# A change to a kernel

A Trainium2 kernel in raw Bass. Each change is traced through the code before it is run; then its result is given, and at the end why.

## The inputs

From the reference program:

~~~python
D_MODEL = 1024
BATCH = 1
SEQ = 1024
DEPTH = 1
MEM_LEN = 256
RWKV_HEAD_DIM = 64
RWKV_WIDTH = D_MODEL // 2
RWKV_HEADS = RWKV_WIDTH // RWKV_HEAD_DIM
DECAY_LORA = 64
ICLR_LORA = 64
GATE_LORA = 160
RWKV_IN = 3 * RWKV_WIDTH + DECAY_LORA + ICLR_LORA + GATE_LORA
RWKV_GN_EPS = 64e-5
DIFF_HEAD_DIM = 64
DIFF_WIDTH = D_MODEL - RWKV_WIDTH
DIFF_HEADS = DIFF_WIDTH // (2 * DIFF_HEAD_DIM)
DIFF_IN = 3 * DIFF_WIDTH
MIX_IN = RWKV_IN + DIFF_IN
Q_BLOCK = 128
CROSS_HEADS = 4
CROSS_HEAD_DIM = D_MODEL // CROSS_HEADS
N_EXPERTS = 32
TOP_K = 4
D_FF_EXPERT = D_MODEL
SWIGLU_LIMIT = 7.0
SWIGLU_ALPHA = 1.702
MOE_BLOCK = 128
NORM_EPS = 1e-5
kernel_name = 'hymba_rwkv7_diffattn_moe_layer'
_drawn_inputs = setup_inputs
def setup_inputs(seed: int = 0) -> dict:
    key = jax.random.key(seed)
    ks = iter(jax.random.split(key, 48))
    f32 = jnp.float32
    L, D, E, F = DEPTH, D_MODEL, N_EXPERTS, D_FF_EXPERT
    C, d = RWKV_WIDTH, DIFF_HEAD_DIM
    def normal(shape, scale):
        return scale * jax.random.normal(next(ks), shape, f32)
    def gain(shape):
        return 1.0 + 0.02 * jax.random.normal(next(ks), shape, f32)
    def uniform(shape, lo, hi):
        return jax.random.uniform(next(ks), shape, f32, lo, hi)
    return {
        'x': normal((BATCH, SEQ, D), 1.0),
        'mem': normal((BATCH, MEM_LEN, D), 1.0),
        'norm_mix_g': gain((L, D)),
        'w_in': normal((L, D, MIX_IN), D ** -0.5),
        'shift_mu': uniform((L, RWKV_IN), 0.0, 1.0),
        'w0': uniform((L, C), -4.0, 1.0),
        'w_decay_up': normal((L, DECAY_LORA, C), 0.5 * DECAY_LORA ** -0.5),
        'a0': normal((L, C), 0.1),
        'w_iclr_up': normal((L, ICLR_LORA, C), ICLR_LORA ** -0.5),
        'w_gate_up': normal((L, GATE_LORA, C), GATE_LORA ** -0.5),
        'k_k': 0.85 + normal((L, C), 0.02),
        'k_a': gain((L, C)),
        'r_k': normal((L, RWKV_HEADS, RWKV_HEAD_DIM), 0.1),
        'lnx_g': gain((L, C)),
        'lnx_b': normal((L, C), 0.01),
        'lambda_q1': normal((L, d), 0.1),
        'lambda_k1': normal((L, d), 0.1),
        'lambda_q2': normal((L, d), 0.1),
        'lambda_k2': normal((L, d), 0.1),
        'subln_g': gain((L, 2 * d)),
        'w_out': normal((L, D, D), D ** -0.5),
        'norm_cross_g': gain((L, D)),
        'norm_mem_g': gain((L, D)),
        'w_cq': normal((L, D, D), D ** -0.5),
        'w_ckv': normal((L, D, 2 * D), D ** -0.5),
        'w_co': normal((L, D, D), D ** -0.5),
        'norm_ffn_g': gain((L, D)),
        'w_router': normal((L, D, E), D ** -0.5),
        'b_router': normal((L, E), 0.01),
        'w1': normal((L, E, D, 2 * F), D ** -0.5),
        'b1': normal((L, E, 2 * F), 0.01),
        'w2': normal((L, E, F, D), F ** -0.5),
        'b2': normal((L, E, D), 0.01),
        'norm_final_g': gain((D,)),
    }
def setup_inputs(seed=0):
    import zlib
    import numpy as np
    out = dict(_drawn_inputs(seed))
    spreads = {}
    factors = {'k_k': 3.499,
     'lnx_b': 6.765,
     'norm_cross_g': 6.26,
     'norm_mem_g': 4.999,
     'b1': 44.927,
     'b2': 51.434,
     'norm_final_g': 8.076,
     'norm_ffn_g': 5.462,
     'b_router': 8.0}
    for name, (base, spread) in spreads.items():
        noise = np.random.default_rng([zlib.crc32(name.encode()), seed]).standard_normal(out[name].shape)
        drawn = base * np.exp(spread * noise) if base else spread * noise
        out[name] = __import__('jax').numpy.asarray(drawn.astype(out[name].dtype))
    for name, factor in factors.items():
        out[name] = (out[name] * factor).astype(out[name].dtype)
    return out
~~~

## The kernel

This version passes the check below. Parts that the changes do not touch are left out, as marked.

~~~python
from contextlib import ExitStack
import numpy as np
import concourse.bass as bass
from concourse import mybir
F32 = mybir.dt.float32
BF16 = mybir.dt.bfloat16
F32R = mybir.dt.float32r
I32 = mybir.dt.int32
U32 = mybir.dt.uint32
ALU = mybir.AluOpType
ACT = mybir.ActivationFunctionType
AX = mybir.AxisListType.X
P = 128
# ... lines 14 to 16 left out
    def __init__(self, sem, names, back=1):
        self.sem, self.names, self.start = sem, names, max(1, back * len(names))
# ... lines 19 to 21 left out
    def value(self, name, i=0):
        return i * len(self.names) + self.start + self.names.index(name) + 1
    def step(self, name):
        self.at %= len(self.names)
        assert self.names[self.at] == name, (self.names[self.at], name)
        self.at += 1
        return self.sem, 1
    def so_far(self, i=0):
        return i * len(self.names) + self.start + self.at
    def end(self, rounds=1):
        return rounds * len(self.names) + self.start
# ... lines 33 to 36 left out
    def sb(self, name, shape, dt=F32, side=None):
        return self.ctx.enter_context(self.nc.sbuf_tensor(f"{self.name}_{name}", shape, dt, side=side))
# ... lines 39 to 44 left out
    def steps(self, name, names, back=1):
        return Steps(self.sem(name), names, back)
# ... lines 47 to 51 left out
def scope(nc, ctx, name):
    return Scope(nc, ctx, name)
# ... lines 54 to 56 left out
    C.ident = S.sb("ident", [P, P])
# ... lines 58 to 70 left out
def project_channels(nc, name, w, high, low, results, raw, w_in, factors=None, mu=None, also=(), behind=()):
# ... lines 72 to 74 left out
        S = scope(nc, ctx, name)
        w_high = S.sb("w_high", [P, 2, 8, P], F32R)
        w_low = S.sb("w_low", [P, 2, 8, P], F32R)
# ... lines 78 to 85 left out
            empty, emptied = S.sb("empty", [P, T]), S.sem("emptied")
# ... lines 87 to 178 left out
        C.vector[name] = part
# ... lines 180 to 186 left out
    C.qk_scale = S.sb("qk_scale", [P, 2])
    C.cross_scale = S.sb("cross_scale", [P, 2])
    C.lam = S.sb("lam", [P, 1])
    return places
def front(nc, I, u, pieces, high, low, kv_rows, places, C, next_w, next_raw, next_in):
    D, TT = 1024, 8
# ... lines 193 to 198 left out
        S = scope(nc, ctx, "front")
        gains = S.sb("gains", [P, D])
        mem_gains = S.sb("mem_gains", [P, D])
        rows = S.sb("rows", [P, 2, D])
        junk = S.sb("junk", [P, D])
        stage = S.sb("stage", [P, 2, 512])
        w_high = S.sb("w_high", [P, 2, 8, 256], F32R)
        w_low = S.sb("w_low", [P, 2, 8, 256], F32R)
        sums, mean, root, rstd = (S.sb(n, [P, TT + 2]) for n in ("sums", "mean", "root", "rstd"))
# ... lines 208 to 220 left out
        pe_steps = S.steps("pe", ["mem0", "mem1"] + [n for m in range(8) for n in [f"kv{m}"] + [f"turn{t}" for t in turns_after.get(m, [])]] +
                           [f"value{t}" for t in range(TT)])
        act_steps = S.steps("act", ["mem_sum0", "mem_sum1", "mem_root", "mem0", "mem1"] + [f"sum{t}" for t in range(TT)] + ["root"] +
                            [n for m in range(8) for n in [f"kv{m}"] + ([f"split{m - 6}"] if m >= 6 else []) +
                             [f"high{t}" for t in turns_after.get(m, [])]] +
                            ["powers"] + [f"value{t}" for t in range(TT)])
        dve_steps = S.steps("dve", ["mem_mean", "mem_rstd", "mem_rows0", "mem_rows1", "mean", "rstd", "rows0", "rows1"] +
                            [n for t in range(TT) for n in ([f"split{t - 6}"] if t >= 6 else []) + [f"low{t}"] + ([f"rows{t + 2}"] if t + 2 < TT else [])] +
                            ["q_scale", "k_scale", "cross_scale", "product0", "product1", "sums", "difference", "lambda"])
# ... lines 230 to 306 left out
                def square(x, column, name):
                    act.wait_ge(act_steps.sem, act_steps.so_far())
                    act.activation(junk[:], x, ACT.Square, accum_out=sums[:, column:column + 1]).then_inc(*act_steps.step(name))
# ... lines 310 to 321 left out
                act.wait_ge(dve_steps.sem, dve_steps.value("mean"))
# ... lines 323 to 346 left out
                    dve.tensor_scalar(mean[:, part], sums[:, part], 1.0 / D, EPS, ALU.mult, ALU.add).then_inc(*dve_steps.step(prefix + "mean"))
# ... lines 348 to 394 left out
    H, T, B = 4, 1024, 8
# ... lines 396 to 405 left out
    gate = across[:, 0:4, :]
# ... lines 407 to 410 left out
    up_wa, up_g, root = bias[:, 0:512], bias[:, 512:1024], bias[0:32, 0:QUARTER]
# ... lines 412 to 416 left out
    corr, level, blocks, own = masks
    square = blocks
    with ExitStack() as ctx:
        S = scope(nc, ctx, "mixing")
        w_high = S.sb("w_high", [P, 2, 8, P], F32R)
        w_low = S.sb("w_low", [P, 2, 8, P], F32R)
# ... lines 423 to 426 left out
        gain = S.sb("gain", [P, 1])
        stat = S.sb("stat", [P, 3 * N])
        sums, mean, rstd = (stat[:, i * N:(i + 1) * N] for i in range(3))
# ... lines 430 to 465 left out
        masked = S.steps("masks", ["gather0", "ones", "gather1", "gather2", "zeros", "corr0", "corr1", "corr2", "corr3", "zero", "b0", "own0", "b1", "b2", "own1", "own2"] +
                         [f"l{l}_{w}" for l in range(4, 7) for w in ("one", "low", "high")] + ["spread0", "spread1", "spread2"])
# ... lines 468 to 513 left out
                pool.wait_ge(taken.sem, taken.value("square", N - 1))
# ... lines 515 to 598 left out
                    pe.wait_ge(weights_copied.sem, weights_copied.value("weights", n - 1))
# ... lines 600 to 606 left out
                    pe.wait_ge(weights_copied.sem, weights_copied.value("weights", n))
# ... lines 608 to 614 left out
                    pe.wait_ge(weights_copied.sem, weights_copied.value("weights", min(N - 1, 8 * h + 10)))
# ... lines 616 to 746 left out
                        act.wait_ge(normed.sem, normed.value("gain"))
# ... lines 748 to 892 left out
                    dve.wait_ge(taken.sem, taken.value("square", 8 * h + 7))
# ... lines 894 to 950 left out
                dve.wait_ge(act_keys.sem, act_keys.value("root"))
# ... lines 952 to 964 left out
def rwkv_keys(nc, u, a, kkn, root, spread, grow, C):
    with ExitStack() as ctx:
        S = scope(nc, ctx, "keys")
# ... lines 968 to 974 left out
        with nc.Block() as block:
# ... lines 976 to 999 left out
            def _(dve):
                dve.sem_inc(normal.sem, normal.start)
                dve.tensor_scalar(other[:], C.vector["k_a"], -1.0, 1.0, ALU.mult, ALU.add).then_inc(known, 1)
                for c in range(4):
                    dve.wait_ge(widened.sem, widened.value(f"wide{c}"))
                    dve.scalar_tensor_tensor(kkn[:, c, :], u[:, 4 + c, :], C.vector["k_k"][:, c:c + 1], wide[c][:],
                                             ALU.mult, ALU.mult).then_inc(*normal.step(f"kkn{c}"))
                for c in range(4):
                    dve.wait_ge(grown.sem, grown.value(f"grow{c}"))
# ... lines 1009 to 1015 stand in the diff
    HALF = M * M + M
    flat = nc.dram_tensor("lower_rows", [H * 2 * HALF], F32).ap()
    lower = flat.rearrange("(h s a) -> s h a", h=H, s=2)[:, :, 0:M * M].rearrange("s h (p c) -> s p h c", c=M)
# ... lines 1019 to 1029 stand in the diff
        prod, inv = (room[:, 9216 + 512 * j:9728 + 512 * j].rearrange("p (g n) -> p g n", g=H) for j in range(2))
        rhs = room[:, 10240:10752]
        invT = [more_room[:, 512 * j:512 * j + 512].rearrange("p (g n) -> p g n", g=H) for j in range(2)]
        part = [more_room[:, 1024 + 512 * j:1536 + 512 * j].rearrange("p (g n) -> p g n", g=H) for j in range(2)]
        centre, bonus = (last_room[:, 512 * j:512 * j + 512].rearrange("p (c n) -> p c n", c=CT) for j in range(2))
        ar = [room[:, 10752:11776].rearrange("p (c s w n) -> p c s w n", c=CT, s=2, w=2)] + [S.sb(f"ar{j}", [P, CT, 2, 2, M])[:] for j in range(2)]
        falling = S.sb("falling", [P, CT, 2, M + 1])
        state = room[:, 11776:12032]
        ends = S.sb("ends", [P, CT, 2 * NCH])
        block16 = [S.sb(f"block{j}", [GROUPS * H, SIDE, SIDE]) for j in range(2)]
        eye16 = S.sb("eye16", [GROUPS * H, SIDE, SIDE], BF16)
        small = S.sb("small", [GROUPS * H, SIDE, SIDE])
        outer = S.sb("outer", [GROUPS * H, 64])
        compact = S.sb("compact", [P, H, SIDE])
        mean, variance = S.sb("mean", [P, H]), S.sb("variance", [P, H])
# ... lines 1045 to 1048 left out
        R = S.ps("solving", [P, 2, 512])
# ... lines 1050 to 1065 stand in the diff
        lower_out, block_in, solved_out, compact_in = (S.sem(n) for n in ("lower_out", "block_in", "solved_out", "compact_in"))
        halves = [slice(0, M), slice(M, P)]
        heads = [(c, g) for c in range(CT) for g in range(2)]
# ... lines 1069 to 1080 left out
        with nc.Block() as block:
            @block.sync
            def _(sp):
# ... lines 1084 to 1113 left out
                sp.wait_ge(dve_steps.sem, dve_steps.value(f"bonus_{NCH - 1}"))
                sp.wait_ge(pe_steps.sem, pe_steps.value(f"turn_{NCH - 1}"))
                for c in range(2):
                    load_column_part(sp, next_w, next_raw, next_in, c, 256)
            @block.gpsimd
# ... lines 1119 to 1124 stand in the diff
                    pool.tensor_copy(levels[rows_, 0, :], level_mask[rows_, 0, rows_]).then_inc(*fitted.step(f"low{s}"))
# ... lines 1126 to 1161 left out
                for i in turns:
                    if of(i, 1):
                        parts(i + 1)
                    if of(i, 3):
# ... lines 1166 to 1175 stand in the diff
                        act.wait_ge(pe_steps.sem, pe_steps.value(f"y_{n - 1}"))
                    act.copy(rhs[halves[s], :].rearrange("p (g n) -> p g n", g=2), R[halves[s], :, 0:256]).then_inc(*act_steps.step(f"rhs{s}_{n}"))
                def solution(n, s):
                    act.wait_ge(pe_steps.sem, pe_steps.value(f"solve{s}_{n}"))
                    act.copy(rhs[halves[s], :].rearrange("p (g n) -> p g n", g=2), R[halves[s], :, 256:512]).then_inc(*act_steps.step(f"sol{s}_{n}"))
# ... lines 1181 to 1190 left out
                def result(n):
                    act.wait_ge(pe_steps.sem, pe_steps.value(f"y_{n}"))
                    act.copy(here(outputs, n).rearrange("p c (g n) -> p g c n", g=2),
                             Y[:, :, 0:256].rearrange("p g (c n) -> p g c n", n=M)).then_inc(*act_steps.step(f"y_{n}"))
# ... lines 1195 to 1203 left out
                def square(n):
                    act.wait_ge(dve_steps.sem, dve_steps.value(f"subtract_{n}"))
                    act.activation(here(kka, n), here(outputs, n), ACT.Square).then_inc(*act_steps.step(f"square_{n}"))
                def root(n):
                    act.wait_ge(dve_steps.sem, dve_steps.value(f"variance_{n}"))
                    act.activation(variance[:], variance[:], ACT.Sqrt).then_inc(*act_steps.step(f"root_{n}"))
                def gain(n):
                    act.wait_ge(pe_steps.sem, pe_steps.value(f"rows_{n}"))
                    for c in range(CT):
                        act.activation(here(kka, n)[:, c, :], X[:, 2, c * P:(c + 1) * P], ACT.Identity,
                                       bias=C.vector["lnx_b"][:, c:c + 1], scale=C.vector["lnx_g"][:, c:c + 1]).then_inc(*act_steps.step(f"col{c}_{n}"))
# ... lines 1215 to 1220 stand in the diff
                        gain(i - 2)
                    if of(i, 0):
                        solution(i, 0)
# ... lines 1224 to 1237 left out
                    if of(i, -1):
                        root(i - 1)
                    if of(i, 0):
                        result(i)
                    if of(i, 3):
# ... lines 1243 to 1248 stand in the diff
                dve.sem_inc(dve_steps.sem, dve_steps.start)
# ... lines 1250 to 1263 left out
                def advance(n, s):
# ... lines 1265 to 1285 left out
                def gated(n):
                    cols = here(kka, n)
                    dve.wait_ge(act_steps.sem, act_steps.value(f"col{CT - 1}_{n}"))
                    dve.tensor_tensor(cols, cols, here(fall, n), ALU.add).then_inc(*dve_steps.step(f"with_bonus_{n}"))
                    follows()
                    dve.tensor_tensor(here(gate, n), cols, here(gate, n), ALU.mult).then_inc(*dve_steps.step(f"gate_{n}"))
# ... lines 1292 to 1317 left out
                def deviation(n):
                    dve.wait_ge(act_steps.sem, act_steps.value(f"square_{n}"))
                    dve.tensor_reduce(variance[:].rearrange("p (c g) -> p c g", c=CT), grouped(here(kka, n)), AX,
                                      ALU.add).then_inc(*dve_steps.step(f"squares_{n}"))
                    follows()
                    dve.tensor_scalar(variance[:], variance[:], 1.0 / M, 64e-5, ALU.mult, ALU.add).then_inc(*dve_steps.step(f"variance_{n}"))
                def scaled(n):
                    dve.wait_ge(act_steps.sem, act_steps.value(f"root_{n}"))
                    dve.reciprocal(mean[:], variance[:]).then_inc(*dve_steps.step(f"rstd_{n}"))
                    follows()
                    dve.tensor_tensor(grouped(here(outputs, n)), grouped(here(outputs, n)), spread(mean[:]), ALU.mult).then_inc(*dve_steps.step(f"rows_{n}"))
# ... lines 1329 to 1340 left out
                dve.memset(state, 0.0).then_inc(*edges.step("state"))
                dve.tensor_tensor(ends[:].unsqueeze(3), whole[:, :, :, M - 1:M], whole[:, :, :, 31:32], ALU.subtract).then_inc(*edges.step("end"))
                dve.wait_ge(edges.sem, edges.so_far())
                dve.tensor_tensor(ends[:, :, 0:2 * NCH - 1].unsqueeze(3), ends[:, :, 0:2 * NCH - 1].unsqueeze(3), whole[:, :, 1:2 * NCH, 31:32],
# ... lines 1345 to 1350 stand in the diff
                        gated(i - 2)
                    if of(i, 0):
                        advance(i, 0)
# ... lines 1354 to 1373 left out
                    if of(i, 1):
# ... lines 1375 to 1380 stand in the diff
            def _(pe):
# ... lines 1382 to 1386 left out
                def of_state(n, s):
# ... lines 1388 to 1392 left out
                        pe.wait_ge(edges.sem, edges.value("state"))
# ... lines 1394 to 1401 left out
                def solve(n, s):
                    pe.wait_ge(act_steps.sem, act_steps.value(f"rhs{s}_{n}"))
                    pe.wait_ge(dve_steps.sem, dve_steps.value(f"t5_{n}"))
                    for c, g in heads:
                        ins = pe.matmul(R[halves[s], g, 256 + c * M:256 + c * M + M], invT[n % 2][halves[s], 4 * g + c, :], rhs[halves[s], at(c, g)],
                                        start=False, stop=True, skip_group_check=True)
                    ins.then_inc(*pe_steps.step(f"solve{s}_{n}"))
                def to_state(n, s):
                    pe.wait_ge(act_steps.sem, act_steps.value(f"sol{s}_{n}"))
                    if s == 0:
                        pe.wait_ge(act_steps.sem, act_steps.value(f"b_{n}"))
                    for c, g in heads:
                        ins = pe.matmul(Y[halves[g], s, 256 + c * M:256 + c * M + M], vkb[n % 2][halves[s], 2, cols(c, g)], rhs[halves[s], at(c, g)],
# ... lines 1415 to 1421 stand in the diff
                                            start=False, stop=True, skip_group_check=True)
                    ins.then_inc(*pe_steps.step(f"y_{n}"))
# ... lines 1424 to 1518 left out
                def turn_rows(n):
# ... lines 1520 to 1522 left out
                    else:
                        pe.wait_ge(act_steps.sem, act_steps.value(f"col{CT - 1}_{n - 1}"))
                    for c in range(CT):
# ... lines 1526 to 1531 stand in the diff
                        products(i + 2, "b", 0, kka)
                    if of(i, 0):
                        solve(i, 0)
# ... lines 1535 to 1555 left out
                    if of(i, 1):
# ... lines 1557 to 1559 left out
                        begin_state(i + 1)
# ... lines 1561 to 1574 stand in the diff
        sums, mean, root, rstd = (S.sb(n, [P, TT]) for n in ("sums", "mean", "root", "rstd"))
# ... lines 1576 to 1581 left out
            return f"c{c}_{t}"
# ... lines 1583 to 1592 stand in the diff
                             ([f"rest{s - 3}"] if 0 <= s - 3 < TT else []) +
                             ([f"rstd{s - 1}", f"rows{s - 1}"] if 0 <= s - 1 < TT else [])])
        with nc.Block() as block:
# ... lines 1596 to 1602 stand in the diff
                    sp.dma_start(x[:, t * D:(t + 1) * D], load[t * P:(t + 1) * P, :]).then_inc(x_in[t], 16)
                part(2)
                part(3)
                sp.wait_ge(dve_steps.sem, dve_steps.value(f"w{PARTS - 2}"))
                load_first_tiles(sp, next_w, next_raw, next_in)
            @block.scalar
            def _(act):
                act.sem_inc(act_steps.sem, act_steps.start)
                def weights_high(c):
# ... lines 1612 to 1621 stand in the diff
                    weights_high(c)
                for s in steps_of:
                    if 0 <= s - 1 < TT:
                        t = s - 1
                        act.wait_ge(dve_steps.sem, dve_steps.value(f"mean{t}"))
# ... lines 1627 to 1633 left out
                    if 0 <= s - 2 < TT:
                        t = s - 2
                        act.wait_ge(pe_steps.sem, pe_steps.value(f"turn{t}"))
                        to = high[:, :, t * P:(t + 1) * P]
# ... lines 1638 to 1640 left out
            def _(dve):
                dve.sem_inc(dve_steps.sem, dve_steps.start)
                def weights_low(c):
# ... lines 1644 to 1650 stand in the diff
                    dve.wait_ge(act_steps.sem, act_steps.value(f"high{t}"))
                    dve.tensor_tensor(low[:, :, now], lhs[:, :, now], high[:, :, now].bitcast(F32),
                                      ALU.subtract).then_inc(*dve_steps.step(f"low{t}"))
                def add(c, t):
                    dve.wait_ge(pe_steps.sem, pe_steps.value(cell(c, t)))
                    if c == 0:
# ... lines 1657 to 1664 stand in the diff
                for c in range(LAST):
                    for t in range(TT):
                        add(c, t)
                    if c + 2 < PARTS:
                        weights_low(c + 2)
                for s in steps_of:
# ... lines 1671 to 1676 left out
                    if 0 <= s - 3 < TT:
                        t = s - 3
                        now = slice(t * P, (t + 1) * P)
# ... lines 1680 to 1695 left out
            def _(pe):
                pe.sem_inc(pe_steps.sem, pe_steps.start)
# ... lines 1698 to 1714 stand in the diff
                        products(c, t)
# ... lines 1716 to 1729 left out
def cross_attention(nc, qT, kT, v, arrived, oT, C, next_w, next_raw, next_in):
    H, M = 4, 256
    with ExitStack() as ctx:
        S = scope(nc, ctx, "cross")
        prob = S.sb("prob", [P, 2, H * M])
        probT = S.sb("probT", [P, 2 * H, P])
        high = S.sb("high", [P, 2, H])
# ... lines 1737 to 1766 left out
                    pe.wait_ge(copied.sem, copied.value("weights", t - 1))
# ... lines 1768 to 1771 left out
                    pe.wait_ge(copied.sem, copied.value("weights", t))
# ... lines 1773 to 1836 left out
NE, TOPK, T_ALL = 32, 4, 1024
# ... lines 1838 to 1843 left out
SLOTS = 32 * 6
PITCH = T_ALL + 80
LISTED = -(-(NE * PITCH + SLOTS) // P) * P
ROWS = T_ALL + LISTED // P
# ... lines 1848 to 1857 left out
EARLY = [P, 6160]
def project_norm_route(nc, I, across, x, h_rows, sum_rows, floors, listed, filled, pieces, loaded, high, low, raw, w_in, R, C):
    D, T, COLS, TT = 1024, 1024, 256, 8
    PARTS = D // COLS
    LAST = PARTS - 1
    PAIRED = PARTS - 2
# ... lines 1864 to 1866 left out
        S = scope(nc, ctx, "w_co")
        w_high = S.sb("w_high", [P, 2, 8, COLS], F32R)
        w_low = S.sb("w_low", [P, 2, 8, COLS], F32R)
        rows = S.sb("rows", [P, 2, D])
# ... lines 1871 to 1877 left out
        sums, mean, root, rstd, total, lead = (S.sb(n, [P, TT]) for n in ("sums", "mean", "root", "rstd", "total", "lead"))
        weights = S.sb("weights", [P, 8, NE])
        base, number = (S.sb(n, [P, NE]) for n in ("base", "number"))
        room = S.sb("room", [P, NE])
# ... lines 1882 to 1885 left out
        before = S.sb("before", [P, TT + 1, NE])
# ... lines 1887 to 1889 left out
        place, spot = S.sb("place", [P, TT, NE]), S.sb("spot", [P, 2, TOPK, NE])
# ... lines 1891 to 1893 left out
        first = S.sb("first", [P, NE + 1])
        window, reach = (S.sb(n, [P, 1]) for n in ("window", "reach"))
        own, begun, hot, spilled = S.sb("own", [P, NE]), S.sb("begun", [P, NE + 1]), S.sb("hot", [P, NE]), S.sb("spilled", [P, NE])
# ... lines 1897 to 1912 left out
        order = [(c, t) for c in range(PAIRED) for t in range(TT)]
# ... lines 1914 to 1918 left out
        pe_steps = S.steps("pe", [n for c in range(PAIRED) for n in [cell(c, t) for t in range(TT)] + (["biases"] if c == 0 else [])] +
                           [n for s in steps_of for n in at(s, 0, f"c{PAIRED}_") + at(s, 1, f"c{LAST}_") +
                            at(s, 3, "turn") + at(s, 4, "logits") + at(s, 5, "rank")] +
                           ["count", "table"])
# ... lines 1923 to 1969 left out
                def weights_high(c):
                    act.wait_ge(w_in[c % 2], 16 * (c // 2 + 1))
                    if c >= 2:
                        act.wait_ge(pe_steps.sem, pe_steps.value(cell(c - 2, TT - 1)))
                        act.wait_ge(dve_steps.sem, dve_steps.value(f"w{c - 2}"))
                    act.copy(w_high[:, c % 2], raw[:, c % 2]).then_inc(*act_steps.step(f"w{c}"))
# ... lines 1976 to 2023 left out
                def weights_low(c):
                    dve.wait_ge(act_steps.sem, act_steps.value(f"w{c}"))
                    if c >= 2:
                        dve.wait_ge(pe_steps.sem, pe_steps.value(cell(c - 2, TT - 1)))
                    dve.tensor_tensor(w_low[:, c % 2], raw[:, c % 2], w_high[:, c % 2].bitcast(F32),
                                      ALU.subtract).then_inc(*dve_steps.step(f"w{c}"))
                def tile_low(t):
                    now = slice(t * P, (t + 1) * P)
                    dve.wait_ge(act_steps.sem, act_steps.value(f"high{t}"))
                    dve.tensor_tensor(low[:, :, now], across[:, :, now], high[:, :, now].bitcast(F32),
                                      ALU.subtract).then_inc(*dve_steps.step(f"low{t}"))
# ... lines 2035 to 2286 left out
def experts(nc, I, x_all, h_rows, sum_rows, floors, listed, filled, spare, raw, loaded, gains, gain_in, summed, out, R, C):
# ... lines 2288 to 2290 left out
    with ExitStack() as ctx:
# ... lines 2292 to 2343 left out
        with nc.Block() as block:
# ... lines 2345 to 2472 left out
                def square(t):
                    act.wait_ge(summed[t], 16)
                    act.wait_ge(act_norm.sem, act_norm.so_far())
                    act.activation(junk, tiles[t], ACT.Square, accum_out=stat[:, 0, t:t + 1]).then_inc(*act_norm.step(f"sum{t}"))
                def root(h):
                    act.wait_ge(dve_norm.sem, dve_norm.value(f"mean{h}"))
                    act.activation(stat[:, 2, 4 * h:4 * h + 4], stat[:, 1, 4 * h:4 * h + 4], ACT.Sqrt).then_inc(*act_norm.step(f"root{h}"))
# ... lines 2480 to 2556 left out
            def _(dve):
# ... lines 2558 to 2578 left out
                def weigh(k):
                    G = GROUPS_OF[k]
# ... lines 2581 to 2690 left out
                def turn_rows(n, r):
                    pe.wait_ge(act_y.sem, act_y.value(f"d{n}", r))
                    if n == 0:
                        pe.wait_ge(dve_hidden.sem, dve_hidden.value("lin1_3", r))
                    return pe.transpose(up[:, n // 4, n % 4 * P:(n % 4 + 1) * P], yT[:, n, 0:P], C.ident[:])
# ... lines 2696 to 2745 left out
def build(nc, I, out, stop=99):
    C = Constants()
    Scope.spent = []
    with ExitStack() as top:
        G = scope(nc, top, "g")
# ... lines 2751 to 2757 left out
        across = G.sb("across", [P, 8, 1024])
        yT, oT = across[:, 0:4, :], across[:, 4:8, :]
        w_in = I["w_in"][0]
# ... lines 2761 to 2763 left out
        w_out_in = [G.sem(f"w_out_in{j}") for j in range(2)]
        with ExitStack() as mix:
            M = scope(nc, mix, "m")
            masks = (M.sb("corr_mask", [P, 3, P], BF16), M.sb("level_mask", [P, 3, P], BF16), M.sb("head_blocks", [P, P]),
                     M.sb("own_group", [P, 8]))
            with ExitStack() as c:
                S = scope(nc, c, "h")
                high, low = S.sb("high", [P, 8, 1024], F32R), S.sb("low", [P, 8, 1024], F32R)
                qk_raw = across[:, 4:6, :].rearrange("p j (k n) -> p j k n", k=8)
                qk_in = [S.sem(f"qk_in{j}") for j in range(2)]
                front(nc, I, u, [across[:, 2 * n:2 * n + 2, :].rearrange("p a (b n) -> p (a b) n", n=256) for n in range(4)],
                      high, low, kv_rows, places, C, w_in[:, 1824:2848], qk_raw, qk_in)
                raw, both, bias = (M.sb(n, shape, side="right") for n, shape in
                                   (("raw", [P, 2, 8, P]), ("both", [P, 8192]), ("bias", [P, 1024])))
                mixing(nc, I, u, across, high, low, qk_raw, qk_in, raw, both, bias, masks, C)
# ... lines 2779 to 2791 stand in the diff
        W = scope(nc, top, "held")
        raw = held
        first_raw = raw[:, 0].rearrange("p k n -> p (k n)").rearrange("p (j k n) -> p j k n", j=2, k=8)
# ... lines 2795 to 2803 stand in the diff
            qT = S.sb("qT", [P, 8, 1024])
            arrived = S.sem("arrived")
            project_channels(nc, "cross_q", I["w_cq"][0], high, low, [qT[:, n, :] for n in range(8)], first_raw, q_in,
# ... lines 2807 to 2827 left out
        with ExitStack() as c:
            H = scope(nc, c, "w_co")
            high, low = H.sb("high", [P, 8, 1024], F32R), H.sb("low", [P, 8, 1024], F32R)
        pieces = G.sb("pieces", [P, 4, 8, 512])
        with ExitStack() as c:
            E = scope(nc, c, "early")
# ... lines 2834 to 2866 left out
~~~

## The check

Each version is built for the chip and then run in the instruction-level simulator with its race detector on. The run must end, and the outputs must be finite and agree with the reference within bounds. A version can fail by a data race, a semaphore race, a deadlock, NaN or inf, wrong values, a read of memory that it has not written, or a refusal by the build. The simulator fills memory that was never written with NaN and refuses most reads of bytes that still belong to an earlier tile.

## Change 1, to the kernel above

~~~diff
--- before.py
+++ after.py
@@ -1009,7 +1009,7 @@
                     dve.wait_ge(normal.sem, normal.value(f"kkn{c}"))
                     dve.tensor_tensor(a[:, c, :], a[:, c, :], kkn[:, c, :], ALU.mult).then_inc(*normal.step(f"kka{c}"))
                 dve.wait_ge(normal.sem, normal.end())
-def rwkv_chunks(nc, u, kka, kkn, fall, room, more_room, last_room, masks, gate, C, next_w, next_raw, next_in, behind):
+def rwkv_chunks(nc, u, kka, kkn, fall, room, more_room, last_room, masks, gate, C, next_w, next_raw, next_in, behind, next_lhs, next_parts):
     corr_mask, level_mask, blocks, own = masks
     NCH, H, CT, M = 8, 8, 4, 64
     SIDE, GROUPS = 16, 8
@@ -1019,11 +1019,11 @@
     diagonal = flat.rearrange("(b a) -> b a", b=H * GROUPS)[:, 0:SIDE * M].rearrange("b (j c) -> b j c", c=M)[:, :, 0:SIDE]
     solved = nc.dram_tensor("solved_rows", [H, P, SIDE], F32).ap()
     r, k, v, outputs = u[:, 0:4, :], u[:, 4:8, :], u[:, 8:12, :], u[:, 4:8, :]
-    turns = range(-3, NCH + 2)
+    turns = range(-3, NCH + 1)
     with ExitStack() as ctx:
         S = scope(nc, ctx, "chunk")
-        def names(*order):
-            return [f"{name}_{i + d}" for i in turns for name, d in order if 0 <= i + d < NCH]
+        def names(*order, last, final):
+            return [f"{name}_{i + d}" for i in turns for name, d in {NCH - 1: last, NCH: final}.get(i, order) if 0 <= i + d < NCH]
         corr = [room[:, 2048 * j:2048 * j + 2048].rearrange("p (g a w n) -> p g a w n", g=H, a=2, w=2) for j in range(3)]
         vkb = [room[:, 6144 + 1536 * j:7680 + 1536 * j].rearrange("p (a n) -> p a n", a=3) for j in range(2)]
         empty = room[:, 7680:8704]
@@ -1050,16 +1050,29 @@
         Y = S.ps("output", [P, 2, 512])
         pe_steps = S.steps("products", names(("rhs0", 0), ("b", 2), ("solve0", 0), ("k", 2), ("state0", 0), ("turn", 1), ("rhs1", 0), ("turn_b", 1), ("solve1", 0),
                                              ("bonus", 2), ("state1", 0), ("p4", 1), ("keyed", 1), ("y", 0), ("q4", 1), ("read", 1), ("p5", 1),
-                                             ("begun", 1), ("q5", 1), ("rows", -1)), back=0)
+                                             ("begun", 1), ("q5", 1), ("rows", -1),
+                                             last=(("rhs0", 0), ("solve0", 0), ("state0", 0), ("rhs1", 0), ("solve1", 0), ("rows", -1), ("y", 0)),
+                                             final=(("rows", -1),)), back=0)
         act_steps = S.steps("act", names(("rhs0", 0), ("col0", -2), ("col1", -2), ("col2", -2), ("col3", -2), ("sol0", 0), ("v", 1), ("rhs1", 0), ("k", 1),
                                          ("sol1", 0), ("b", 1), ("square", -1), ("prod4", 1), ("root", -1), ("y", 0),
-                                         ("exp_first", 3), ("exp_r", 3), ("exp_k", 3), ("prod5", 1)), back=0)
+                                         ("exp_first", 3), ("exp_r", 3), ("exp_k", 3), ("prod5", 1),
+                                         last=(("rhs0", 0), ("square", -1), *[(f"col{c}", -2) for c in range(CT)], ("sol0", 0), ("root", -1), ("rhs1", 0),
+                                               ("sol1", 0), *[(f"col{c}", -1) for c in range(CT)], ("y", 0)),
+                                         final=(("square", -1), ("root", -1), *[(f"col{c}", -1) for c in range(CT)])), back=0)
         dve_steps = S.steps("vector", names(("mask_b0", 2), ("mask_b1", 2), ("with_bonus", -2), ("gate", -2), ("add0", 0), ("state0", 0),
                                             ("mask_k0", 2), ("mask_k1", 2), ("inv", 1), ("invT", 1), ("sum", -1), ("mean", -1), ("subtract", -1),
                                             ("add1", 0), ("state1", 0), ("squares", -1), ("variance", -1), ("bonus", 2), ("centre", 3), ("rstd", -1), ("rows", -1),
-                                            ("s4", 1), ("t4", 1), ("b", 3), ("a", 3), ("t5", 1), ("k", 3), ("r", 3)), back=0)
+                                            ("s4", 1), ("t4", 1), ("b", 3), ("a", 3), ("t5", 1), ("k", 3), ("r", 3),
+                                            last=tuple((name, -1) for name in ("sum", "mean", "subtract", "squares", "variance")) +
+                                            (("with_bonus", -2), ("gate", -2), ("add0", 0), ("state0", 0), ("rstd", -1), ("rows", -1)),
+                                            final=tuple((name, -1) for name in ("sum", "mean", "subtract", "squares", "variance", "rstd", "rows")) +
+                                            (("with_bonus", -2), ("gate", -2), ("with_bonus", -1), ("gate", -1))), back=0)
         pool_steps = S.steps("pool", names(("part4", 1), ("part5", 1), ("rk0", 3), ("rk1", 3),
-                                           *[(f"{w}{j}", 2) for j in range(SIDE - 1) for w in (("outer", "row") if j else ("start",))]), back=0)
+                                           *[(f"{w}{j}", 2) for j in range(SIDE - 1) for w in (("outer", "row") if j else ("start",))],
+                                           last=(), final=()), back=0)
+        begun = S.steps("begun", ["weights", "tile"], back=0)
+        begun_rest = S.steps("begun_rest", ["weights", "tile"], back=0)
+        first_high, first_low, tile_high, tile_low = next_parts
         edges = S.steps("edges", ["state", "end", "next"], back=0)
         fitted = S.steps("fitted", [f"{w}{s}" for s in range(2) for w in ("strict", "inclusive", "low", "high", "own")], back=0)
         identity, emptied, factored = S.sem("identity"), S.sem("emptied"), S.sem("factored")
@@ -1119,6 +1132,7 @@
             def _(pool):
                 pool.sem_inc(pool_steps.sem, pool_steps.start)
                 pool.sem_inc(fitted.sem, fitted.start)
+                pool.sem_inc(begun_rest.sem, begun_rest.start)
                 for s, rows_ in enumerate(halves):
                     pool.tensor_copy(tri[rows_, 0, :], corr_mask[rows_, 1, rows_]).then_inc(*fitted.step(f"strict{s}"))
                     pool.tensor_copy(tri[rows_, 1, :], corr_mask[rows_, 0, rows_]).then_inc(*fitted.step(f"inclusive{s}"))
@@ -1166,10 +1180,24 @@
                         weigh(i + 3)
                     if of(i, 2):
                         solve_blocks(i + 2)
+                pool.wait_ge(begun.sem, begun.value("weights"))
+                pool.tensor_tensor(first_low, next_raw[:, 0], first_high.bitcast(F32), ALU.subtract).then_inc(begun_rest.sem, 1)
+                pool.wait_ge(begun.sem, begun.value("tile"))
+                pool.tensor_tensor(tile_low, next_lhs[:, :, 0:P], tile_high.bitcast(F32), ALU.subtract).then_inc(begun_rest.sem, 1)
                 pool.wait_ge(pool_steps.sem, pool_steps.end())
+                pool.wait_ge(begun_rest.sem, begun_rest.end())
             @block.scalar
             def _(act):
                 act.sem_inc(act_steps.sem, act_steps.start)
+                act.sem_inc(begun.sem, begun.start)
+                def first_weights():
+                    act.wait_ge(next_in[0], 16)
+                    act.wait_ge(dve_steps.sem, dve_steps.value(f"a_{NCH - 1}"))
+                    act.copy(first_high, next_raw[:, 0]).then_inc(*begun.step("weights"))
+                def first_tile():
+                    act.wait_ge(pe_steps.sem, pe_steps.value(f"y_{NCH - 2}"))
+                    act.wait_ge(dve_steps.sem, dve_steps.value("gate_0"))
+                    act.copy(tile_high, next_lhs[:, :, 0:P]).then_inc(*begun.step("tile"))
                 def right_side(n, s):
                     act.wait_ge(pe_steps.sem, pe_steps.value(f"rhs{s}_{n}"))
                     if n >= 1:
@@ -1215,6 +1243,8 @@
                 act.wait_ge(edges.sem, edges.value("next"))
                 act.activation(ends[:], ends[:], ACT.Exp, scale=-KAPPA).then_inc(factored, 1)
                 for i in turns:
+                    if i >= NCH - 1:
+                        continue
                     if of(i, 0):
                         right_side(i, 0)
                     if of(i, -2):
@@ -1243,6 +1273,21 @@
                         exponentials(i + 3)
                     if of(i, 1):
                         product(i + 1, 5)
+                last = NCH - 1
+                first_weights()
+                right_side(last, 0)
+                square(last - 1)
+                gain(last - 2)
+                solution(last, 0)
+                first_tile()
+                root(last - 1)
+                right_side(last, 1)
+                solution(last, 1)
+                gain(last - 1)
+                result(last)
+                square(last)
+                root(last)
+                gain(last)
                 act.wait_ge(act_steps.sem, act_steps.end())
             @block.vector
             def _(dve):
@@ -1345,6 +1390,8 @@
                                   ALU.add).then_inc(*edges.step("next"))
                 dve.memset(empty, 0.0).then_inc(emptied, 1)
                 for i in turns:
+                    if i >= NCH - 1:
+                        continue
                     if of(i, 2):
                         masked(i + 2, 0, "b")
                     if of(i, -2):
@@ -1375,6 +1422,17 @@
                         finished(i + 1)
                     if of(i, 3):
                         factors_k_r(i + 3)
+                last = NCH - 1
+                centred(last - 1)
+                deviation(last - 1)
+                gated(last - 2)
+                advance(last, 0)
+                scaled(last - 1)
+                centred(last)
+                deviation(last)
+                scaled(last)
+                gated(last - 1)
+                gated(last)
                 dve.wait_ge(emptied, 1)
                 dve.wait_ge(dve_steps.sem, dve_steps.end())
             @block.tensor
@@ -1415,7 +1473,10 @@
                                         start=False, stop=True, skip_group_check=True)
                     ins.then_inc(*pe_steps.step(f"state{s}_{n}"))
                 def result(n):
-                    pe.wait_ge(dve_steps.sem, dve_steps.value(f"add1_{n}"))
+                    if n < NCH - 1:
+                        pe.wait_ge(dve_steps.sem, dve_steps.value(f"add1_{n}"))
+                    else:
+                        pe.wait_ge(act_steps.sem, act_steps.value(f"sol1_{n}"))
                     for c, g in heads:
                         for s in range(2):
                             ins = pe.matmul(Y[halves[s], g, c * M:c * M + M], corr[n % 3][halves[s], 4 * g + c, 0, 1, :], rhs[halves[s], at(c, g)],
@@ -1526,6 +1587,8 @@
                         ins = pe.transpose(X[:, 2, c * P:(c + 1) * P], here(outputs, n)[:, c, :], C.ident[:])
                     ins.then_inc(*pe_steps.step(f"rows_{n}"))
                 for i in turns:
+                    if i >= NCH - 1:
+                        continue
                     if of(i, 0):
                         of_state(i, 0)
                     if of(i, 2):
@@ -1561,14 +1624,25 @@
                         second_product(i + 1, 5)
                     if of(i, -1):
                         turn_rows(i - 1)
-def project_and_norm(nc, name, lhs, w, x, gain, C, load, high, low, raw, w_in, next_w, next_raw, next_in):
+                last = NCH - 1
+                of_state(last, 0)
+                solve(last, 0)
+                to_state(last, 0)
+                of_state(last, 1)
+                solve(last, 1)
+                turn_rows(last - 1)
+                result(last)
+                turn_rows(last)
+def project_and_norm(nc, name, lhs, w, x, gain, C, load, high, low, raw, w_in, next_w, next_raw, next_in, begin_parts):
     D, T, COLS, TT = 1024, 1024, 256, 8
     PARTS = D // COLS
     LAST = PARTS - 1
     with ExitStack() as ctx:
         S = scope(nc, ctx, name)
-        w_high = S.sb("w_high", [P, 2, 8, COLS], F32R)
-        w_low = S.sb("w_low", [P, 2, 8, COLS], F32R)
+        first = begin_parts(S)
+        first_tile = first[2:4]
+        w_high = [first[0], S.sb("w_high", [P, 8, COLS], F32R)[:]]
+        w_low = [first[1], S.sb("w_low", [P, 8, COLS], F32R)[:]]
         gains = S.sb("gains", [P, D])
         rows = S.sb("rows", [P, 2, D])
         junk = S.sb("junk", [P, D])
@@ -1583,10 +1657,10 @@
         cells = [cell(c, t) for c in range(LAST) for t in range(TT)]
         pe_steps = S.steps("pe", cells + [n for s in steps_of for n in ([cell(LAST, s)] if s < TT else []) +
                                           ([f"turn{s - 2}"] if 0 <= s - 2 < TT else [])])
-        act_steps = S.steps("act", ["high0", "w0"] + [f"high{t}" for t in range(1, TT)] + [f"w{c}" for c in range(1, PARTS)] +
+        act_steps = S.steps("act", [f"high{t}" for t in range(1, TT)] + [f"w{c}" for c in range(1, PARTS)] +
                             [n for s in steps_of for n in ([f"root{s - 1}"] if 0 <= s - 1 < TT else []) +
                              ([f"sum{s}"] if s < TT else []) + ([f"out{s - 2}"] if 0 <= s - 2 < TT else [])])
-        dve_steps = S.steps("dve", ["low0", "w0"] + [f"low{t}" for t in range(1, TT)] + ["w1"] +
+        dve_steps = S.steps("dve", [f"low{t}" for t in range(1, TT)] + ["w1"] +
                             [n for c in range(LAST) for n in [cell(c, t) for t in range(TT)] + ([f"w{c + 2}"] if c + 2 < PARTS else [])] +
                             [n for s in steps_of for n in ([cell(LAST, s)] if s < TT else []) +
                              ([f"mean{s - 1}"] if 0 <= s - 1 < TT else []) +
@@ -1596,7 +1670,8 @@
             @block.sync
             def _(sp):
                 def part(c):
-                    sp.wait_ge(dve_steps.sem, dve_steps.value(f"w{c - 2}"))
+                    if c >= 3:
+                        sp.wait_ge(dve_steps.sem, dve_steps.value(f"w{c - 2}"))
                     load_column_part(sp, w, raw, w_in, c, COLS)
                 sp.dma_start(gains[:], row_to_all(gain)).then_inc(gain_in, 16)
                 for t in range(TT):
@@ -1612,10 +1687,9 @@
                     act.wait_ge(w_in[c % 2], 16 * (c // 2 + 1))
                     if c >= 2:
                         act.wait_ge(pe_steps.sem, pe_steps.value(cell(c - 2, TT - 1)))
-                        act.wait_ge(dve_steps.sem, dve_steps.value(f"w{c - 2}"))
-                    act.copy(w_high[:, c % 2], raw[:, c % 2]).then_inc(*act_steps.step(f"w{c}"))
-                act.copy(high[:, :, 0:P], lhs[:, :, 0:P]).then_inc(*act_steps.step("high0"))
-                weights_high(0)
+                        if c >= 3:
+                            act.wait_ge(dve_steps.sem, dve_steps.value(f"w{c - 2}"))
+                    act.copy(w_high[c % 2], raw[:, c % 2]).then_inc(*act_steps.step(f"w{c}"))
                 for t in range(1, TT):
                     act.copy(high[:, :, t * P:(t + 1) * P], lhs[:, :, t * P:(t + 1) * P]).then_inc(*act_steps.step(f"high{t}"))
                 for c in range(1, PARTS):
@@ -1644,7 +1718,7 @@
                     dve.wait_ge(act_steps.sem, act_steps.value(f"w{c}"))
                     if c >= 2:
                         dve.wait_ge(pe_steps.sem, pe_steps.value(cell(c - 2, TT - 1)))
-                    dve.tensor_tensor(w_low[:, c % 2], raw[:, c % 2], w_high[:, c % 2].bitcast(F32),
+                    dve.tensor_tensor(w_low[c % 2], raw[:, c % 2], w_high[c % 2].bitcast(F32),
                                       ALU.subtract).then_inc(*dve_steps.step(f"w{c}"))
                 def tile_low(t):
                     now = slice(t * P, (t + 1) * P)
@@ -1657,8 +1731,6 @@
                         dve.wait_ge(x_in[t], 16)
                     at = slice(t * D + c * COLS, t * D + (c + 1) * COLS)
                     dve.tensor_tensor(x[:, at], x[:, at], product[:, (c * TT + t) % 4, 0:COLS], ALU.add).then_inc(*dve_steps.step(cell(c, t)))
-                tile_low(0)
-                weights_low(0)
                 for t in range(1, TT):
                     tile_low(t)
                 weights_low(1)
@@ -1698,17 +1770,18 @@
                 def products(c, t):
                     now = slice(t * P, (t + 1) * P)
                     n = c * TT + t
-                    if t == 0:
+                    if t == 0 and c >= 1:
                         pe.wait_ge(dve_steps.sem, dve_steps.value(f"w{c}"))
-                    if c == 0:
+                    if c == 0 and t >= 1:
                         pe.wait_ge(dve_steps.sem, dve_steps.value(f"low{t}"))
                     if n >= 4:
                         pe.wait_ge(dve_steps.sem, dve_steps.value(cell((n - 4) // TT, (n - 4) % TT)))
                     to = product[:, n % 4, 0:COLS]
+                    tile_high, tile_low = (x[:, :, now] for x in (high, low)) if t else first_tile
                     for k in range(8):
-                        pe.matmul(to, high[:, k, now], w_high[:, c % 2, k, :], start=(k == 0), stop=False)
-                        pe.matmul(to, high[:, k, now], w_low[:, c % 2, k, :], start=False, stop=False)
-                        ins = pe.matmul(to, low[:, k, now], w_high[:, c % 2, k, :], start=False, stop=(k == 7))
+                        pe.matmul(to, tile_high[:, k, :], w_high[c % 2][:, k, :], start=(k == 0), stop=False)
+                        pe.matmul(to, tile_high[:, k, :], w_low[c % 2][:, k, :], start=False, stop=False)
+                        ins = pe.matmul(to, tile_low[:, k, :], w_high[c % 2][:, k, :], start=False, stop=(k == 7))
                     ins.then_inc(*pe_steps.step(cell(c, t)))
                 for c in range(LAST):
                     for t in range(TT):
@@ -2779,13 +2852,17 @@
             recycle(nc)
             with ExitStack() as c:
                 room = scope(nc, c, "r").sb("room", [P, 16384])
+                def begin_of(y):
+                    return [y[:, n:n + 2048].rearrange("p (k n) -> p k n", k=8).bitcast(F32R) for n in (0, 2048)] + \
+                           [y[:, n:n + 1024].rearrange("p (k n) -> p k n", k=8).bitcast(F32R) for n in (4096, 5120)]
                 fall, a = (both[:, 4096 * j:4096 * j + 4096].rearrange("p (c n) -> p c n", c=4) for j in range(2))
                 spread = raw[0:32].rearrange("p j k n -> p (j k n)").rearrange("p (a n) -> p a n", n=P)
                 kkn, grow = (room[:, j:j + 4096].rearrange("p (c n) -> p c n", c=4) for j in (0, 4096))
                 rwkv_keys(nc, u, a, kkn, bias[0:32, 0:256], spread, grow, C)
                 rwkv_chunks(nc, u, a, kkn, fall, room[:, 4096:16384], raw.rearrange("p j k n -> p (j k n)"), bias, masks, yT, C,
                             I["w_out"][0], held, w_out_in,
-                            [(rows[n:min(n + P, ROWS)], filled) for rows in (h_rows, sum_rows) for n in range(T_ALL, ROWS, P)])
+                            [(rows[n:min(n + P, ROWS)], filled) for rows in (h_rows, sum_rows) for n in range(T_ALL, ROWS, P)],
+                            across, begin_of(room))
             if stop < 4:
                 return
         recycle(nc)
@@ -2795,9 +2872,13 @@
         q_in, w_co_in = ([W.sem(f"{n}{j}") for j in range(2)] for n in ("q_in", "w_co_in"))
         with ExitStack() as c:
             H = scope(nc, c, "hc")
-            high, low = H.sb("high", [P, 8, 1024], F32R), H.sb("low", [P, 8, 1024], F32R)
+            high, low = (H.sb(n, [P, 8, 1024], F32R, side="right") for n in ("high", "low"))
+            def same_place(S):
+                S.sb("masks_place", [P, 520])
+                return begin_of(S.sb("begun", [P, 6144]))
             project_and_norm(nc, "w_out", across, I["w_out"][0], x, I["norm_cross_g"][0], C, load=I["x"][0], high=high, low=low,
-                             raw=raw, w_in=w_out_in, next_w=I["w_cq"][0], next_raw=first_raw, next_in=q_in)
+                             raw=raw, w_in=w_out_in, next_w=I["w_cq"][0], next_raw=first_raw, next_in=q_in,
+                             begin_parts=same_place)
             S = scope(nc, c, "cr")
             kT = raw[:, 1]
             v = S.sb("v", [P, 4, 2, 256])
~~~

### Trace

1. Hunks in order.
- Signature of `rwkv_chunks`: adds `next_lhs`, `next_parts`.
- `turns` shrinks from -3..9 to -3..8; `names` takes a separate order at i=7 (`last`) and i=8 (`final`).
- Step lists for PE, ACT, DVE and Pool get those orders; semaphores `begun` and `begun_rest` are new.
- Pool: two subtracts into `first_low` and `tile_low`, and an end wait.
- ACT: `first_weights`, `first_tile`; loop cut at i=6 and an explicit tail.
- DVE and PE: the same cut and tails; `result(7)` waits `sol1_7` in place of `add1_7`.
- `project_and_norm`: first weight part and first tile come from `begin_parts`; `high0`, `w0`, `low0` steps and their waits go; `w_high`, `w_low` become two-element lists.
- `build`: `begin_of` views of `room`; `high`, `low` move to the right side; `same_place` allocates 520 and 6144 columns.

2. Step lists against code, PE. Trips up to i=6 use the old order. At i=6, `("rows", -1)` gives rows_5. `last` gives rhs0_7, solve0_7, state0_7, rhs1_7, solve1_7, rows_6, y_7; `final` gives rows_7. The tail issues `of_state`, `solve`, `to_state`, `of_state`, `solve`, `turn_rows(6)`, `result(7)`, `turn_rows(7)`: equal, so the assert in `step` holds.

3. ACT: i=6 ends with square_5, root_5, col_4, y_6. `last`: rhs0_7, square_6, col0..3_5, sol0_7, root_6, rhs1_7, sol1_7, col_6, y_7; `final`: square_7, root_7, col_7. The code order is the same; `first_weights` and `first_tile` step only `begun`. DVE: sum, mean, subtract, squares, variance of 6, with_bonus_5, gate_5, add0_7, state0_7, rstd_6, rows_6; then the five of 7, rstd_7, rows_7, bonus and gate of 6 and of 7. The calls centred(6), deviation(6), gated(5), advance(7,0), scaled(6), centred(7), deviation(7), scaled(7), gated(6), gated(7) match. For Pool, i=7 and i=8 held no valid name before either, since every offset is at least 1.

4. Dropped names are state1_7 on PE and add1_7, state1_7 on DVE. The printed waiter, `result`, asks for add1 only when `n < NCH - 1`. `of_state(n, 0)` would need the previous chunk's state, and there is no chunk 8. Every `value` of a kept name is looked up by index, so the shorter lists stay consistent, including `end()`.

5. Deadlock by hand. ACT opens the tail on `next_in[0]` ≥ 16 and a_7. The DMA waits bonus_7 (i=5) and turn_7 (i=6), both before the tail, so it does not depend on ACT's tail. rhs0_7 leads to sol0_7, state0_7 on PE, add0_7 and state0_7 on DVE, then rhs1_7. Before add0_7 the DVE needs square_6 and col3_5; ACT does both before `solution(7,0)`, from subtract_6 and rows_5. root_6 needs variance_6, which precedes gated(5). rows_6 on PE needs scaled(6), which needs root_6; ACT does root_6 before rhs1_7. col_6 follows rows_6, PE y_7 needs sol1_7, and centred(7) needs ACT's y_7. No cycle.

6. Does the weaker wait on `result(7)` open a PSUM collision? It writes `Y[halves[s], g, 0:256]`, banks 0 and 1. advance(7,0) works on the state half of Y. The interior of `of_state` is left out, but the recurrence makes rhs1_7 depend on DVE state0_7, after add0_7, and sol1_7 depends on rhs1_7 through solve1. advance(7,1) no longer exists, nor PE state1_7. The Trainium skill says under PSUM that any two engines on one bank and quadrant collide, even at different columns; here the remaining DVE access is before. ACT reads Y only after y_7. X slot 2: turn_rows(6) waits col3_5, turn_rows(7) waits col3_6.

7. Shared `mean` and `variance`. Can centred(7) overwrite `mean` while rows_6 reads it? ACT's y_7 follows col_6, which follows PE rows_6, which transposes what DVE rows_6 wrote; centred(7) starts after y_7. deviation(7) writes `variance` after square_7, later than rstd_6. kka columns of 6: gain(6) overwrites the squares after rows_6, hence after squares_6. These close.

8. Early weights. `begin_of(room)` puts `first_high` at columns 0:2048 and `first_low` at 2048:4096, the bytes of `kkn`. ACT waits a_7; the list puts `a` at offset 3, so a_7 is the last. The body using kkn is left out; no printed line reads kkn later. Pool writes `first_low` only after `begun` "weights". `next_raw[:, 0]` is covered by the DMA count of 16.

9. Early tile. `tile_high` at 4096:5120 and `tile_low` at 5120:6144 are chunk-room 0:2048, exactly `corr[0]`. Chunks 0, 3, 6 use it; ACT waits y_6, the last printed reader, and chunk 7 uses corr[1]. The source is `across[:, :, 0:P]`: the yT half is gate columns of chunk 0, covered by `gate_0`; the oT half comes from earlier blocks, and no printed line rewrites it here.

10. Semaphores. Both lists have two names and back=0, so start is 1, weights 2, tile 3, end 3. ACT raises `begun` 1, 2, 3; Pool waits 2 and 3. Pool raises `begun_rest` 1, 2, 3 and waits 3 before the block ends. ACT is strict FIFO by the Trainium skill's PSUM page, so 2 means the weights copy. Pool's two subtracts do not read each other, so the Q7-core hazard is absent. Pool operands are SBUF, fp32 in and F32R out; no PSUM.

11. Next block. PE reads `begun` with no wait for c=0, t=0. Who wrote it? The bytes were written as `room`. Addresses: masks take 768 + 768 + 512 + 32 = 2080 bytes, and 520 × 4 = 2080. `room` is the next left allocation after the "h" scope closes; `raw`, `both`, `bias` are on the right. In "hc", `high`, `low` are on the right, `W` shows semaphores only, and `begin_parts(S)` is the first allocation. So `begun` starts at room column 0, with identical views. Writers are finished by Pool's final wait. No line writes under the name `begun` before PE's first read of it; the bytes are written at that address, and whether ownership is tracked by name across scopes is not printed. This is the main risk, with a producer check on F32R second.

12. The rest of `project_and_norm`. `high[:, :, 0:P]` is unwritten at first, but `products` uses `first_tile` for t=0 in every c; the output writes it later. Part 2 goes to raw slot 0, whose readers ended with the previous block; c=2 waits `w_in[0]` ≥ 32 and cell(0,7) before overwriting `first_high`. Part 3 still waits w1. ACT list high1..7, w1..3 and DVE list low1..7, w1 match the calls. The generator's `x` is local to it.

13. Space: the pair of weight buffers was 32768 bytes; now 2080 + 24576 + 16384 = 43040, about 10 KiB more. Tensors of the whole cannot all be seen, so no total is formed; mixing holds `high`, `low`, 44 KiB on the right and 16 KiB of weights, while this block holds `high`, `low`, 43 KiB and 16 KiB of `gains`, `rows`, `junk`: slightly less.

14. Weighing: no cycle, unmatched step or unordered write was found. The riskiest access is PE's first read of `begun`; its bytes are closed by the 2080-byte match and `begun_rest.end()`. What remains is a possible refusal of that read (G) or of its F32R view (H). The forecast is a pass.

Verdict before the run: it passes the check (chance of passing: 70 in 100).

### Result

The version read memory that it had not written, or went out of bounds.

~~~text
RuntimeError: Attempt to read data for sbuf tensor w_out_begun (id: 66) accessed memory that's potentially conflicting with
  - r_room (line 38, 
~~~

## Why change 1 failed

Another version passed the same check. Against the failing version (the hunks that bear on the fault; one other is left out):

~~~diff
--- before.py
+++ after.py
@@ -2851,18 +2852,19 @@
                 mixing(nc, I, u, across, high, low, qk_raw, qk_in, raw, both, bias, masks, C)
             recycle(nc)
             with ExitStack() as c:
-                room = scope(nc, c, "r").sb("room", [P, 16384])
-                def begin_of(y):
-                    return [y[:, n:n + 2048].rearrange("p (k n) -> p k n", k=8).bitcast(F32R) for n in (0, 2048)] + \
-                           [y[:, n:n + 1024].rearrange("p (k n) -> p k n", k=8).bitcast(F32R) for n in (4096, 5120)]
+                with ExitStack() as early:
+                    former = scope(nc, early, "former").sb("former", [P, 6144])
+                begun = scope(nc, c, "begun").sb("begun", [P, 6144], F32R)
+                begun = [begun[:, n:n + k * 256].rearrange("p (k n) -> p k n", k=8) for n, k in ((0, 8), (2048, 8), (4096, 4), (5120, 4))]
+                room = scope(nc, c, "r").sb("room", [P, 10240])
                 fall, a = (both[:, 4096 * j:4096 * j + 4096].rearrange("p (c n) -> p c n", c=4) for j in range(2))
                 spread = raw[0:32].rearrange("p j k n -> p (j k n)").rearrange("p (a n) -> p a n", n=P)
-                kkn, grow = (room[:, j:j + 4096].rearrange("p (c n) -> p c n", c=4) for j in (0, 4096))
+                kkn, grow = (x[:, 0:4096].rearrange("p (c n) -> p c n", c=4) for x in (former, room))
                 rwkv_keys(nc, u, a, kkn, bias[0:32, 0:256], spread, grow, C)
-                rwkv_chunks(nc, u, a, kkn, fall, room[:, 4096:16384], raw.rearrange("p j k n -> p (j k n)"), bias, masks, yT, C,
+                rwkv_chunks(nc, u, a, kkn, fall, (former[:, 4096:6144], room), raw.rearrange("p j k n -> p (j k n)"), bias, masks, yT, C,
                             I["w_out"][0], held, w_out_in,
                             [(rows[n:min(n + P, ROWS)], filled) for rows in (h_rows, sum_rows) for n in range(T_ALL, ROWS, P)],
-                            across, begin_of(room))
+                            across, begun)
             if stop < 4:
                 return
         recycle(nc)
@@ -2875,7 +2877,8 @@
             high, low = (H.sb(n, [P, 8, 1024], F32R, side="right") for n in ("high", "low"))
             def same_place(S):
                 S.sb("masks_place", [P, 520])
-                return begin_of(S.sb("begun", [P, 6144]))
+                S.sb("begun_place", [P, 6144])
+                return begun
             project_and_norm(nc, "w_out", across, I["w_out"][0], x, I["norm_cross_g"][0], C, load=I["x"][0], high=high, low=low,
                              raw=raw, w_in=w_out_in, next_w=I["w_cq"][0], next_raw=first_raw, next_in=q_in,
                              begin_parts=same_place)
~~~

The rule comes from the check's text and from the message: most reads of bytes that still belong to an earlier tile are refused.

In the failing version Pool and ACT write the split parts through `begin_of(room)`, so the bytes belong to `r_room`. Then `same_place` allocates a new tensor, `begin_of(S.sb("begun", [P, 6144]))`. No instruction writes under that name before PE uses it. `products(0, 0)` reads `first_tile` and `w_high[0]`, with both waits removed for that cell. It is likely the first refused read; the message names `w_out_begun` and `r_room`, not the instruction.

The repair allocates one F32R tensor `begun`, has the chunk block write it, and returns that handle: `return begun`. `S.sb("begun_place", [P, 6144])` only keeps later allocations off its bytes. `kkn` and a part handed to the chunks move to `former`, an expired tensor at the place `begun` takes.

The repair answers the checker's ownership rule; the printed layout gives the same bytes. The masks take 768 + 768 + 512 + 32 = 2080 bytes, equal to 520 × 4, and Pool's `begun_rest.end()` wait precedes the block's end. A chip has no tensor names, so only the checker appears to object; some allocations are left out, and a chip was not run.

The trace in hindsight. Step 11 went wrong. It found the fact, "No line writes under the name `begun`" before PE's first read, and then set it aside as "whether ownership is tracked by name across scopes is not printed". It is printed: the check "refuses most reads of bytes that still belong to an earlier tile". The string `S.sb("begun", [P, 6144])` makes a new tensor, and the last printed writes to those bytes go through `room`. Those two lines decide the case before any run.

Step 14 repeated the error by letting the 2080-byte match close the access. Equal addresses are what bring about the overlap with `r_room`; they cannot close it.

Before the change, these reads were protected because `weights_high(0)`, `weights_low(0)`, `high0` and `tile_low(0)` wrote the block's own tensors first. Step 13's comparison leaves out the other tensors of both blocks, so it bounds nothing; its 43040 bytes recount correctly, but they are 42 KiB, not 43. Step 3 also misstates where the old ACT order ends at i=6: by the printed list the `col` steps of chunk 4 come before sol0_6, and prod5_7 follows y_6; the tail it then compares is right, so nothing rested on this. The F32R view that the trace feared is not what the message reports; the passing version types `begun` as F32R.

To carry over. When a change hands data between blocks by allocating a second tensor at the same address, check that the reader uses the very handle that was written. Matching bytes and ordered semaphores do not satisfy a checker that tracks which tensor owns them.
